# A change to a kernel

A Trainium2 kernel in raw Bass. Each change is traced through the code before it is run; then its result is given, and at the end why.

## The inputs

From the reference program:

~~~python
D_MODEL = 1024
BATCH = 1
SEQ = 2048
DEPTH = 1
D_MIX = D_MODEL
D_GLA = D_MIX // 2
D_CONV = D_MIX - D_GLA
GLA_HEADS = 4
GLA_DV = D_GLA // GLA_HEADS
GLA_DK = GLA_DV // 2
GLA_DQK = GLA_HEADS * GLA_DK
GLA_LOWRANK = 16
GATE_NORMALIZER = 16.0
CHUNK = 64
CONF_KERNEL = 31
CONF_GROUPS = 4
FFN_HIDDEN = 2816
FFN_KERNEL = 3
N_MOD = 6
EPS = 1e-6
SPLITS = (GLA_DQK, 2 * GLA_DQK, 2 * GLA_DQK + D_GLA, 2 * GLA_DQK + 2 * D_GLA,
          2 * GLA_DQK + 2 * D_GLA + GLA_LOWRANK)
IN_COLS = 2 * GLA_DQK + 2 * D_GLA + GLA_LOWRANK + 2 * D_CONV
kernel_name = "hymba_gla_conformer_convffn_adaln"
_drawn_inputs = setup_inputs
def setup_inputs(seed: int = 0) -> dict:
    key = jax.random.key(seed)
    ks = jax.random.split(key, 22)
    def nrm(k, shape, scale):
        return jax.random.normal(k, shape, jnp.float32) * scale
    F2 = 2 * FFN_HIDDEN
    return {
        "x": nrm(ks[0], (BATCH, SEQ, D_MODEL), 1.0),
        "c": nrm(ks[1], (BATCH, D_MODEL), 1.0),
        "ada_w": nrm(ks[2], (DEPTH, D_MODEL, N_MOD * D_MODEL), D_MODEL ** -0.5),
        "ada_b": nrm(ks[3], (DEPTH, N_MOD * D_MODEL), 0.02),
        "norm1_g": 1.0 + nrm(ks[4], (DEPTH, D_MODEL), 0.02),
        "w_in": nrm(ks[5], (DEPTH, D_MODEL, IN_COLS), D_MODEL ** -0.5),
        "w_alpha": nrm(ks[6], (DEPTH, GLA_LOWRANK, GLA_DQK), GLA_LOWRANK ** -0.5),
        "b_alpha": nrm(ks[7], (DEPTH, GLA_DQK), 0.1),
        "gla_norm_g": 1.0 + nrm(ks[8], (DEPTH, GLA_DV), 0.02),
        "conf_dw_w": nrm(ks[9], (DEPTH, CONF_KERNEL, D_CONV), CONF_KERNEL ** -0.5),
        "conf_dw_b": nrm(ks[10], (DEPTH, D_CONV), 0.02),
        "conf_gn_g": 1.0 + nrm(ks[11], (DEPTH, D_CONV), 0.02),
        "conf_gn_b": nrm(ks[12], (DEPTH, D_CONV), 0.02),
        "conf_pw_w": nrm(ks[13], (DEPTH, D_CONV, D_CONV), D_CONV ** -0.5),
        "conf_pw_b": nrm(ks[14], (DEPTH, D_CONV), 0.02),
        "w_out": nrm(ks[15], (DEPTH, D_MIX, D_MODEL), D_MIX ** -0.5),
        "norm2_g": 1.0 + nrm(ks[16], (DEPTH, D_MODEL), 0.02),
        "w_up": nrm(ks[17], (DEPTH, D_MODEL, F2), D_MODEL ** -0.5),
        "ffn_dw_w": nrm(ks[18], (DEPTH, FFN_KERNEL, F2), FFN_KERNEL ** -0.5),
        "ffn_dw_b": nrm(ks[19], (DEPTH, F2), 0.02),
        "w_down": nrm(ks[20], (DEPTH, FFN_HIDDEN, D_MODEL), FFN_HIDDEN ** -0.5),
        "final_g": 1.0 + nrm(ks[21], (D_MODEL,), 0.02),
    }
def setup_inputs(seed=0):
    import zlib
    import numpy as np
    out = dict(_drawn_inputs(seed))
    spreads = {}
    factors = {'norm1_g': 3.88,
     'gla_norm_g': 7.395,
     'conf_dw_b': 27.143,
     'conf_gn_g': 64.0,
     'conf_gn_b': 64.0,
     'conf_pw_b': 57.264,
     'norm2_g': 13.232,
     'ffn_dw_b': 14.087,
     'final_g': 7.694}
    for name, (base, spread) in spreads.items():
        noise = np.random.default_rng([zlib.crc32(name.encode()), seed]).standard_normal(out[name].shape)
        drawn = base * np.exp(spread * noise) if base else spread * noise
        out[name] = __import__('jax').numpy.asarray(drawn.astype(out[name].dtype))
    for name, factor in factors.items():
        out[name] = (out[name] * factor).astype(out[name].dtype)
    return out
~~~

## The kernel

This version passes the check below. Parts that the changes do not touch are left out, as marked.

~~~python
from contextlib import ExitStack
import concourse.bass as bass
from concourse import mybir
F32 = mybir.dt.float32
F32R = mybir.dt.float32r
U8 = mybir.dt.uint8
ALU = mybir.AluOpType
ACT = mybir.ActivationFunctionType
P = 128
SEQ, D = 2048, 1024
KD = D // P
HALF = 1024
NHALF = SEQ // HALF
TT = HALF // P
NB = HALF // 512
CHUNK = 64
NCH = HALF // CHUNK
HEADS, DK, DV = 4, 64, 128
LOWRANK = 16
# ... lines 20 to 22 left out
FH = 2816
HT = FH // P
NG = HT // 2
# ... lines 26 to 32 left out
S_A = 0
# ... lines 34 to 38 left out
S_OUT = 25
S_FFN = 33
NSLAB = S_FFN + 3 * HT
PER = dict(
# ... lines 43 to 50 stand in the diff
    sc_zero=1, sckt_done=TT, sckt_read=TT, kv_done=TT, state_ready=2 * TT, o_done=TT,
    o_sq=8, o_scaled=8, o_ss=4, o_ln=2, o_rstd=4, o_gated=4,
    cent_done=4, cent_sq=4, cent_out=4, var_done=4, gn_ln=4, gn_rstd=4, gn_done=4, gn_silu=4, pwin_hi=4, pwin_lo=4,
    pwout_hi=4, pwout_lo=4, o_hi=4, o_lo=4, y_tr=8, y_added=8,
    gt2_diag=1, gt2_tr=1, gt2_ready=1,
    u_in=2 * HT, conv_half=2 * HT, conv_ready=2 * HT, silu_ready=HT, s_prod=HT, s_hi=HT, s_lo=HT,
    down_done=NG * TT, down_added=NG * TT, final_done=TT,
)
CREDIT = dict(split_done=2, slab_done=3, h_lo=1, conv_ready=4, down_done=8, down_added=1, y_added=1, y_tr=1,
              pwout_lo=1)
def build(nc, x, c, ada_w, ada_b, norm1_g, w_in, w_alpha, b_alpha, gla_norm_g, conf_dw_w, conf_dw_b,
          conf_gn_g, conf_gn_b, conf_pw_w, conf_pw_b, w_out, norm2_g, w_up, ffn_dw_w, ffn_dw_b, w_down,
          final_g, out):
    with ExitStack() as ctx:
        def sb(name, shape, dt=F32):
            return ctx.enter_context(nc.sbuf_tensor(name, shape, dt))
        sem = {n: ctx.enter_context(nc.semaphore(n)) for n in PER}
        once = {n: ctx.enter_context(nc.semaphore(n)) for n in (
            "vec_in", "ident_zero", "ident_ready", "mask_one", "mask_tri", "mask_ready", "ones_set", "center_ready",
            "consts_set", "vec_tr", "vec_ready", "c_in", "c_silu", "mod_acc", "mod_sum", "mod_ready", "scale_ready",
            "alpha_in", "ada_in0", "ada_in1", "ada_in2")}
        def at(name, h, k, passed=0):
            const = h * PER[name] + k + CREDIT.get(name, 0)
            return sem[name], passed + const if const else passed
# ... lines 75 to 78 left out
        resid = sb("resid", [P, TT, D])
# ... lines 80 to 83 left out
        ident = sb("ident", [P, P])
        ones = sb("ones", [P, P])
# ... lines 86 to 90 left out
        mod = sb("mod", [P, 6 * KD])
        scale1 = sb("scale1", [P, KD])
        scale2 = sb("scale2", [P, KD])
# ... lines 94 to 99 stand in the diff
        eps_col = sb("eps_col", [P, 1])
        c_act = sb("c_act", [P, KD])
        def view(at_, n):
            return arena[:, at_:at_ + n]
# ... lines 104 to 106 left out
        q_st = view(6144, 4096).rearrange("p (a t) -> p a t", a=4)
# ... lines 108 to 114 left out
        gn_r = [view(4096 + i * 1024, 1024) for i in range(4)]
        gn_sq = [view(8192 + i * 1024, 1024) for i in range(2)]
        def over(name, at_):
# ... lines 118 to 129 stand in the diff
            return ps[hp][:, j % 2 * 512:j % 2 * 512 + 512].rearrange("p (t d q) -> p d t q", t=2, d=2)
        t_buf = [tmp[:, 0:1024], tmp[:, 1024:2048]]
        hs = [tmp[:, 0:512], tmp[:, 512:1024]]
        junk = tmp[:, 1024:2048]
# ... lines 134 to 136 left out
        ps = [ctx.enter_context(nc.psum_tensor(f"ps{i}", [P, 1024], F32)) for i in range(4)]
# ... lines 138 to 157 left out
            return tmp[:, n * P:(n + 1) * P]
        ADA_N = 256
# ... lines 160 to 184 stand in the diff
                load_ada(n)
            sp.dma_start(vec_rows(0)[0:8, :], rows(norm1_g)).then_inc(once["vec_in"], 16)
            sp.dma_start(vec_rows(0)[8:16, :], rows(norm2_g)).then_inc(once["vec_in"], 16)
            sp.dma_start(vec_rows(0)[16:64, :], rows(ada_b)).then_inc(once["vec_in"], 16)
            sp.dma_start(vec_rows(0)[64:65, :], gla_norm_g).then_inc(once["vec_in"], 16)
            sp.dma_start(vec_rows(0)[65:67, :], rows(b_alpha)).then_inc(once["vec_in"], 16)
            for n, v in enumerate((conf_dw_b, conf_gn_g, conf_gn_b, conf_pw_b)):
                sp.dma_start(vec_rows(0)[67 + 4 * n:71 + 4 * n, :], rows(v)).then_inc(once["vec_in"], 16)
            sp.dma_start(vec_rows(0)[83:127, :], rows(ffn_dw_b)).then_inc(once["vec_in"], 16)
            sp.dma_start(vec_rows(1)[0:124, :], conf_dw_w[0].rearrange("k (a p) -> (k a) p", p=P)).then_inc(once["vec_in"], 16)
# ... lines 195 to 207 left out
            for h in range(NHALF):
# ... lines 209 to 213 left out
                def up(g, s, k):
                    for i in range(4):
                        col = g * 256 + (FH if i % 2 else 0) + (i // 2) * P
                        load(h, s + i, (s + i) % 3, up_v[:, :, bass.ds(col, P)], k)
# ... lines 218 to 220 left out
                up(0, S_FFN, 0)
                with sp.Fori(0, NG // 2) as gg:
                    for b in range(2):
# ... lines 224 to 229 stand in the diff
            nc.gpsimd.memset(ident[:, :], 0.0).then_inc(once["ident_zero"], 1)
            pool.wait_ge(once["ident_zero"], 1)
            nc.gpsimd.affine_select(out=ident[:, :], in_=ident[:, :], compare_op=ALU.not_equal, fill=1.0, base=0,
# ... lines 233 to 242 left out
            def split(h, s, k, kr, n=1024, down=None, downs=0):
                slot = s % 3
                pool.wait_ge(*at(f"raw_in{slot}", h, 16 * (s // 3 + 1), kr * 16))
                r = raw[slot][:, 0:n]
                if down is not None:
                    nc.gpsimd.tensor_tensor(r, r, gt2_row, ALU.mult).then_inc(sem["down_scaled"], 1)
                    pool.wait_ge(*at("down_scaled", h, down + 1, downs))
                pool.wait_ge(*at("slab_done", h, s - 2, k))
                pool.sem_inc(sem["slot_taken"], 1)
                nc.gpsimd.tensor_scalar(w_hi[slot][:, 0:n], r, 1.0, 0.0, ALU.mult, ALU.add).then_inc(sem["split_hi"], 1)
# ... lines 253 to 266 stand in the diff
                        s0 = S_FFN + 4 + 6 * b
                        for i in range(4):
                            split(h, s0 + i, gg * 12, gg * 4)
# ... lines 270 to 276 left out
        def _(pe):
            for n in ("slab_done", "y_tr", "down_done"):
                pe.sem_inc(sem[n], CREDIT[n])
            mm = nc.tensor.matmul
            pe.wait_ge(once["vec_in"], 13 * 16)
            pe.wait_ge(once["ident_ready"], 1)
            for n, r in enumerate((127, 124, 88, 44)):
                last = nc.tensor.transpose(ps[3][:, n * P:n * P + r], vec_rows(n)[0:r, :], ident[0:r, 0:r])
            last.then_inc(once["vec_tr"], 1)
            def mod_sum(first, last):
                for n in range(first, last):
                    pe.wait_ge(once["mod_acc"], KD * (n + 1))
                    for m in range(2):
                        dst, j = (ps[0], 2 * n + m) if n < ADA_1 else (ps[3], 2 * (n - ADA_1) + m)
                        ins = mm(dst[:, j:j + 1], acc_buf(n)[:, m * P:(m + 1) * P], ones[:, 0:1], start=True, stop=True)
                    ins.then_inc(once["mod_sum"], 1)
            pe.wait_ge(once["ones_set"], 1)
            mod_sum(0, ADA_1)
            def norm_transposes(h, w):
# ... lines 296 to 308 stand in the diff
            def pw_in(k):
                return pwin_hi[k // 2][:, k % 2, :], pwin_lo[k // 2][:, k % 2, :]
            def project(dst, slot, K, src=act_in, ready=()):
                wh = w_hi[slot][:, :].rearrange("p (k n) -> p k n", n=P)
                wl = w_lo[slot][:, :].rearrange("p (k n) -> p k n", n=P)
# ... lines 314 to 321 stand in the diff
                        last = mm(dst[:, cols], wl[:, k, :], hi[:, cols], start=False, stop=(k == K - 1))
                last.then_inc(sem["slab_done"], 1)
            def slab(h, s, ready=()):
                pe.wait_ge(*at("split_done", h, s + 1))
                pe.wait_ge(*at(pf(s)[0], h, pf(s)[1]))
                if S_PW <= s < S_OUT:
                    project(ps[s % 2], s % 3, 4, src=pw_in)
                else:
                    project(ps[s % 2], s % 3, KD, ready=ready)
            def turn(src, dst, done):
                for t in range(TT):
                    last = nc.tensor.transpose(dst[:, t * P:(t + 1) * P], src[:, t * P:(t + 1) * P], ident[:, :])
# ... lines 334 to 408 left out
            def o_squares(h, head):
                if head < 2:
                    pe.wait_ge(*at("cent_out", h, head + 3))
                    pe.wait_ge(*at("o_sq", h, 8))
# ... lines 413 to 423 stand in the diff
                for tt in range(TT):
                    pe.wait_ge(*at("down_added", h, g0 * TT + tt - 1, g * TT))
                    tok = slice(tt * P, (tt + 1) * P)
                    for nb in range(2):
                        dst = ps[2 + tt % 2][:, nb * 512:(nb + 1) * 512]
                        cols = slice(nb * 512, (nb + 1) * 512)
                        for b in range(2):
# ... lines 431 to 433 left out
                            last = mm(dst, s_lo[par][:, b, tok], wh[:, cols], start=False, stop=(b == 1))
                            if (tt, nb, b) == (TT - 1, 1, 0):
                                last.then_inc(sem["slab_done"], 1)
                    last.then_inc(sem["down_done"], 1)
# ... lines 438 to 446 stand in the diff
                for a in range(2):
                    for nb in range(NB):
                        cols = slice(nb * 512, nb * 512 + 512)
                        last = mm(ps[2 + a][:, cols], alpha[:, a * P:(a + 1) * P], a_lr[0:LOWRANK, cols],
                                  start=True, stop=True)
                last.then_inc(sem["z_done"], 1)
# ... lines 453 to 483 left out
                o_squares(h, 3)
                slab(h, S_PW + 2)
# ... lines 486 to 505 stand in the diff
                        for b in range(2):
                            up(h, S_FFN + 4 + 6 * p + 2 * b, gg * 12, gg * 4, 2 * p + 2 + b)
                        down(h, S_FFN + 8 + 6 * p, gg * 12, p, gg * 2, p)
                down(h, NSLAB - 2, 0, (NG - 1) % 2, 0, NG - 1)
        @block.scalar
# ... lines 511 to 523 stand in the diff
            A(fw[:, 0:88], ps[3][:, 2 * P:2 * P + 88], ACT.Copy)
# ... lines 525 to 540 stand in the diff
                    act.wait_ge(*at("norm_tr", h, w * 16 + j + 1))
                    act.wait_ge(*at("h_lo", h, w * 16 + j - 1))
                    A(hs[j % 2], ps[2 + j % 4 // 2][:, j % 2 * 512:j % 2 * 512 + 512], ACT.Identity,
                      scale=scale[:, k:k + 1], bias=mod[:, shift + k:shift + k + 1]).then_inc(sem["hs_ready"], 1)
            def free(s, ins):
                ins.then_inc(sem[pf(s)[0]], 1)
            def sigmoid(h, i):
                s = S_U + 2 * i
                act.wait_ge(*at("slab_done", h, s + 1))
                if i >= 2:
# ... lines 551 to 563 stand in the diff
                    A(q_in[:, a, :], ps[2 + a][:, :], ACT.Abs, bias=b)
                    ins = A(k_in[:, a, :], ps[2 + a][:, :], ACT.Identity, bias=b)
                ins.then_inc(sem["z_read"], 1)
                act.wait_ge(*at("z_read", h, 1))
                A(q_in, q_in, ACT.Exp, scale=-1.0).then_inc(sem["z_exp"], 1)
                act.wait_ge(*at("z_exp", h, 1))
                A(q_in, q_in, ACT.Ln, bias=1.0).then_inc(sem["zl_ready"], 1)
# ... lines 571 to 573 left out
                A(k_in, k_out, ACT.Exp, scale=-1.0 / GATE).then_inc(sem["ref_exp"], 1)
# ... lines 575 to 581 left out
                A(cum, cum, ACT.Exp, scale=1.0 / GATE).then_inc(sem["exps_ready"], 1)
                sigmoid(h, 2)
                sigmoid(h, 3)
                def v_ready(i):
                    act.wait_ge(*at("v_tr", h, i + 1))
                    A(v_tok[:, :, i * DV:(i + 1) * DV], ps[2 + i % 2][:, :].rearrange("p (t c) -> p t c", t=TT),
                      ACT.Copy).then_inc(sem["v_ready"], 1)
                act.wait_ge(*at("u_split", h, 8))
                for i in range(4):
                    s = S_V + i
                    act.wait_ge(*at("slab_done", h, s + 1))
# ... lines 593 to 598 stand in the diff
                act.wait_ge(*at("qk_in", h, 4))
                free(S_G, A(gate[:, 0, :], ps[S_G % 2][:, :], ACT.Silu))
                v_ready(3)
                for i in range(1, 4):
                    act.wait_ge(*at("slab_done", h, S_G + i + 1))
                    free(S_G + i, A(gate[:, i, :], ps[(S_G + i) % 2][:, :], ACT.Silu))
                for j in range(TT // 2):
                    act.wait_ge(*at("o_done", h, 2 * j + 2))
                    for hp in range(2):
                        A((k_in if hp else q_in)[:, :, j * 2 * P:(j + 1) * 2 * P].rearrange("p d (t q) -> p d t q", t=2),
                          o_bank(hp, j), ACT.Square).then_inc(sem["o_sq"], 1)
# ... lines 610 to 638 left out
                for i in range(4):
                    act.wait_ge(*at("gn_ln", h, i + 1))
                    A(gn_r[i], gn_r[i], ACT.Exp, scale=-0.5).then_inc(sem["gn_rstd"], 1)
                for i in range(4):
                    act.wait_ge(*at("gn_done", h, i + 1))
                    A(conv_buf[i][:, 0:HALF], conv_buf[i][:, 0:HALF], ACT.Silu, scale=vecs[:, V_GG + i:V_GG + i + 1],
                      bias=vecs[:, V_GB + i:V_GB + i + 1]).then_inc(sem["gn_silu"], 1)
                o_rstd(0)
                pw_out(0)
                pw_out(1)
                o_rstd(2)
# ... lines 650 to 670 stand in the diff
                        act.wait_ge(*at("conv_ready", h, 2 * (b - 2) + i + 1, ht * 2))
                        act.wait_ge(*at("s_lo", h, b, ht))
                        n = ht + (b + HT * i)
                        u, src = u_buf[b % 2][i], ps[0 if i else 1]
                        A(u[:, 0:2], ffn_halo[:, bass.ds(n, 1), :].rearrange("p a t -> p (a t)"), ACT.Copy).then_inc(sem["u_in"], 1)
                        act.wait_ge(*at("u_in", h, 2 * b + i + 1, ht * 2))
                        A(u[:, 2:UB], src[:, :], ACT.Copy)
                        A(ffn_halo[:, bass.ds(n, 1), :].rearrange("p a t -> p (a t)"), src[:, HALF - 2:HALF], ACT.Copy)
                        A(c_buf[i], src[:, :], ACT.Identity, scale=fw[:, bass.ds(n + 4 * HT, 1)],
# ... lines 680 to 697 stand in the diff
            for n in ("h_lo", "conv_ready", "down_added", "y_added", "pwout_lo"):
                dve.sem_inc(sem[n], CREDIT[n])
            V.memset(ones[:, :], 1.0 / P).then_inc(once["ones_set"], 1)
# ... lines 701 to 703 left out
            V.memset(eps_col[:, :], EPS).then_inc(once["consts_set"], 1)
            dve.wait_ge(once["ident_ready"], 1)
            dve.wait_ge(once["ones_set"], 1)
            V.tensor_tensor(center[:, :], ident[:, :], ones[:, :], ALU.subtract).then_inc(once["center_ready"], 1)
            def mod_acc(first, last):
                for n in range(first, last):
# ... lines 710 to 713 left out
                    dve.wait_ge(once[f"ada_in{n % 3}"], 16 * (n // 3 + 1))
                    buf, acc = ada_buf(n), acc_buf(n)
                    for k in range(KD):
                        if k == 0:
                            ins = V.tensor_scalar(acc, buf[:, k, :], c_act[:, k:k + 1], None, ALU.mult)
                        else:
# ... lines 720 to 730 stand in the diff
                V.tensor_tensor(lo, src, hi.bitcast(F32), ALU.subtract).then_inc(sem[name + "_lo"], 1)
            def split_norm(h, w):
                for j in range(16):
                    blk, k = j // 8, j % 8
                    cols = slice(blk * 512, blk * 512 + 512)
                    dve.wait_ge(*at("hs_ready", h, w * 16 + j + 1))
                    split(h, act_hi[:, k, cols], act_lo[:, k, cols], hs[j % 2], "h", w * 16 + j + 1)
            def mod_ready(first, src, scale, col, gain):
# ... lines 739 to 743 left out
                V.scalar_tensor_tensor(scale[:, :], mod[:, col:col + 8], 1.0, vecs[:, gain:gain + 8], ALU.add, ALU.mult)\
                    .then_inc(once["scale_ready"], 1)
# ... lines 746 to 755 stand in the diff
                    dve.wait_ge(once["mask_ready"], 1)
# ... lines 757 to 762 stand in the diff
                dve.wait_ge(*at("slab_done", h, S_A + 1))
                V.tensor_copy(a_lr[0:LOWRANK, :], ps[0][0:LOWRANK, :]).then_inc(sem["pfree0"], 1)
                if h == 0:
                    mod_acc(ADA_1 + 2, ADA_1 + 4)
                dve.wait_ge(*at("mask_set", h, 2))
# ... lines 768 to 773 stand in the diff
                dve.wait_ge(*at("cum_ready", h, 1))
                cum_c = cum.rearrange("p a (c t) -> p (a c) t", t=CHUNK)
                out_c = k_out.rearrange("p a (c t) -> p (a c) t", t=CHUNK)
# ... lines 777 to 782 stand in the diff
                def glu(i):
                    s = S_U + 2 * i + 1
                    buf = conv_buf[i + 1]
                    V.tensor_copy(buf[:, 0:HALO], conv_halo[:, i, :])
                    dve.wait_ge(*at("slab_done", h, s + 1))
# ... lines 788 to 793 left out
                def taps(first, last):
                    for n in range(first, last):
                        i, k = n // TAPS, n % TAPS
                        dst = conv_buf[i][:, 0:HALF]
                        src = conv_buf[i + 1][:, k:k + HALF]
# ... lines 799 to 806 left out
                def queries(a):
# ... lines 808 to 811 left out
                    for hd in range(2):
                        d = slice(64 * hd, 64 * hd + 64)
                        ins = V.scalar_tensor_tensor(q_st[d, 2 * a + hd, :], q[d, :], DK ** -0.5, cum[d, a, :],
                                                     ALU.mult, ALU.mult)
                    ins.then_inc(sem["qk_in"], 1)
                    dve.wait_ge(*at("qk_in", h, a + 1))
                    dve.sem_inc(sem[pf(s)[0]], 1)
                def keys(a):
                    s = S_QK + 2 + a
                    dve.wait_ge(*at("slab_done", h, s + 1))
                    V.tensor_tensor(k_in[:, a, :], ps[s % 2][:, :], k_in[:, a, :], ALU.mult)
# ... lines 823 to 829 stand in the diff
                        mod_acc(ADA_1 + (4, 6, 8, 12)[i], ADA_1 + (6, 8, 12, 16)[i])
                    if i < 3:
                        taps(cut[i], cut[i + 1])
                dve.wait_ge(*at("exps_ready", h, 1))
                taps(cut[3], cut[4])
# ... lines 835 to 844 stand in the diff
                taps(cut[5], cut[6])
                keys(0)
# ... lines 847 to 921 left out
                gate_o(3)
                split_o(2)
# ... lines 924 to 943 stand in the diff
                        V.tensor_tensor(resid[:, tt, :], ps[2 + tt % 2][:, :], resid[:, tt, :], ALU.add)\
# ... lines 945 to 950 stand in the diff
                        V.scalar_tensor_tensor(c_buf[i], u[:, 1:1 + HALF], fw[:, bass.ds(n + 2 * HT, 1)], c_buf[i],
                                               ALU.mult, ALU.add).then_inc(sem["conv_half"], 1)
                        dve.wait_ge(*at("conv_half", h, 2 * b + i + 1, ht * 2))
# ... lines 954 to 965 stand in the diff
                    par, bb = g0 % 2, b % 2
                    split(h, s_hi[par][:, bb, :], s_lo[par][:, bb, :], c_buf[1], "s", b + 1, ht)
# ... lines 968 to 970 left out
                    hidden(0, b, 0, 0)
                with dve.Fori(0, NG // 2) as gg:
# ... lines 973 to 984 stand in the diff
def kernel(**inputs):
# ... lines 986 to 999 left out
~~~

## The check

Each version is built for the chip and then run in the instruction-level simulator with its race detector on. The run must end, and the outputs must be finite and agree with the reference within bounds. A version can fail by a data race, a semaphore race, a deadlock, NaN or inf, wrong values, a read of memory that it has not written, or a refusal by the build. The simulator fills memory that was never written with NaN and refuses most reads of bytes that still belong to an earlier tile. The race detector takes semaphore waits and drains, with what follows from them, as order. Queue order serves between TensorE's matmuls and transposes, except in the row-tile case below; on another engine it does not order a compute instruction's write after an earlier compute instruction's read, whatever the distance. It also counts as data races, when nothing orders them, two engines on one PSUM bank and 32-partition quadrant, reads included; two matmuls from different row tiles of one tiling mode into one bank and quadrant; and two Pool instructions in which different Q7 cores both read or both write the same 16 partitions, the cores being counted from each operand's start partition. A wait on an engine's compute instruction covers its earlier compute instructions. Most reads of SBUF or PSUM bytes last written under another tensor's name are refused, padding included.

## Change 1, to the kernel above

~~~diff
--- before.py
+++ after.py
@@ -43,8 +43,9 @@
     raw_in0=16 * NSLAB // 3, raw_in1=16 * NSLAB // 3, raw_in2=16 * NSLAB // 3,
     slot_taken=NSLAB, split_hi=NSLAB, split_done=NSLAB, down_scaled=HT, slab_done=NSLAB,
     pfree0=17 + HT, pfree1=16 + HT,
-    x_in=64, x_again=64, fg_in=16, out_stored=16 * TT,
-    sumsq=3 * TT, ln_done=3, rstd_ready=3, xh_ready=2 * TT, norm_tr=32, hs_ready=32, h_hi=32, h_lo=32,
+    x_in0=16, x_in1=16, x_in2=16, x_in3=16, x_again=64, fg_in=16, out_stored=16 * (TT - 2), cum_stored=16 * 2,
+    sumsq=3 * TT, sum_all=1, ln_done=3, rstd_ready=3, xh_ready=TT, xh_pool=TT,
+    final_sq=TT, final_ln=2, final_rstd=2, norm_tr=32, hs_ready=32, h_hi=32, h_lo=32,
     z_done=1, z_read=1, z_exp=1, zl_ready=1, mask_set=2, log_decay=1, cum_ready=1, ref_ready=1, ref_exp=1,
     last_ready=1, decay_ready=1, exps_ready=1, u_split=8, conv_tap=4 * TAPS,
     v_tr=4, v_ready=4, qk_in=4,
@@ -94,6 +95,7 @@
         alpha = sb("alpha", [LOWRANK, 256])
         c_col = sb("c_col", [P, KD])
         stat = sb("stat", [P, 2 * TT])
+        fstat = sb("fstat", [P, 2 * TT])
         decay = sb("decay", [P, 2, NCH])
         conv_halo = sb("conv_halo", [P, 4, HALO])
         ffn_halo = sb("ffn_halo", [P, 2 * HT, 2])
@@ -118,12 +120,13 @@
             return nc.alloc_sbuf_tensor_at(name, [P, 2, HALF], F32R, offset=arena_at + 4 * at_)
         pwin_hi = [over("pwin_hi0", 0), over("pwin_hi1", 6144)]
         pwin_lo = [over("pwin_lo0", 4096), over("pwin_lo1", 8192)]
-        xhat = view(0, 8192).rearrange("p (a t) -> p a t", a=TT)
         UB = 1026
+        s_at = 4 * UB + 3072
+        xhat = [view(t * D if t < 6 else s_at + 4096 + (t - 6) * D, D) for t in range(TT)]
+        final_row = view(s_at + 4096 + 2048, D)
         u_buf = [[view((2 * b + i) * UB, UB) for i in range(2)] for b in range(2)]
         c_buf = [view(4 * UB + i * 1024, 1024) for i in range(2)]
         gt2_row = view(4 * UB + 2048, 1024)
-        s_at = 4 * UB + 3072
         s_hi = [over(f"s_hi{g}", s_at + 4096 * g) for g in range(2)]
         s_lo = [over(f"s_lo{g}", s_at + 4096 * g + 2048) for g in range(2)]
         def o_bank(hp, j):
@@ -160,25 +163,31 @@
         ADA_1, ADA_ALL = 2 * D // ADA_N, 6 * D // ADA_N
         def ada_buf(n):
             if n < ADA_1:
-                buf = view(8192 + n % 3 * 2048, 2048)
+                buf = view((6144, 8192, 13320)[n % 3], 2048)
             else:
                 t = (0, 2, 6)[n % 3]
                 buf = resid[:, t:t + 2, :].rearrange("p a b -> p (a b)")
             return buf.rearrange("p (k n) -> p k n", k=KD)
         def acc_buf(n):
             if n < ADA_1:
-                at_ = 14336 + n % 4 * ADA_N
+                at_ = 10240 + n % 4 * ADA_N
             else:
                 at_ = (7168, 9216)[n % 8 // 4] + n % 4 * ADA_N
             return view(at_, ADA_N)
+        EARLY = 6 * P
+        def final_order(h):
+            return (4, 5, 6, 7, 0, 1, 2, 3) if h < NHALF - 1 else tuple(range(TT))
+        def store(eng, h):
+            for n, t in enumerate(final_order(h)):
+                eng.wait_ge(*at("final_done", h, n + 1))
+                eng.dma_start(out[0].rearrange("(a p) d -> p a d", p=P)[:, h * TT + t:h * TT + t + 1, :],
+                              resid[:, t:t + 1, :]).then_inc(sem["cum_stored" if t in (4, 5) else "out_stored"], 16)
         @block.sync
         def _(sp):
             sp.dma_start(c_col[:, :], c.rearrange("o (p k) -> (o p) k", p=P)).then_inc(once["c_in"], 16)
             ada_v = ada2.rearrange("(p k) n -> p k n", p=P)
             def load_ada(n):
-                if n == ADA_1:
-                    sp.wait_ge(*at("xh_ready", 0, TT))
-                if n >= 3 and not ADA_1 <= n < ADA_1 + 3:
+                if n >= 3:
                     sp.wait_ge(once["mod_acc"], KD * (n - 2))
                 sp.dma_start(ada_buf(n), ada_v[:, :, n * ADA_N:(n + 1) * ADA_N]).then_inc(once[f"ada_in{n % 3}"], 16)
             for n in range(3):
@@ -224,6 +233,9 @@
                         up(gg * 2 + (b + 1), S_FFN + 4 + 6 * b, gg * 12)
                         down(gg * 2 + b, S_FFN + 8 + 6 * b, gg * 12)
                 down(NG - 1, NSLAB - 2, 0)
+            store(sp, NHALF - 1)
+            sp.wait_ge(sem["out_stored"], NHALF * PER["out_stored"])
+            sp.wait_ge(sem["cum_stored"], NHALF * PER["cum_stored"])
         @block.gpsimd
         def _(pool):
             pool.sem_inc(sem["split_done"], CREDIT["split_done"])
@@ -253,14 +265,22 @@
                 pool.wait_ge(*at("split_hi", h, s + 1, k))
                 nc.gpsimd.tensor_tensor(w_lo[slot][:, 0:n], r, w_hi[slot][:, 0:n].bitcast(F32), ALU.subtract)\
                     .then_inc(sem["split_done"], 1)
+            def normed(h, w):
+                pool.wait_ge(*at("rstd_ready", h, 3 if w else 2))
+                for t in range(4, TT):
+                    nc.gpsimd.tensor_scalar(xhat[t], resid[:, t, :] if w else xhat[t], stat[:, TT + t:TT + t + 1], None,
+                                            ALU.mult).then_inc(sem["xh_pool"], 1)
             for h in range(NHALF):
+                normed(h, 0)
                 with pool.Fori(0, S_PW // 3) as j:
                     for i in range(3):
                         split(h, i, j * 3, j)
                 for s in range(S_PW, S_FFN):
                     split(h, s, 0, 0, n=512 if s < S_OUT else 1024)
-                for s in range(S_FFN, S_FFN + 4):
+                for s in range(S_FFN, S_FFN + 3):
                     split(h, s, 0, 0)
+                normed(h, 1)
+                split(h, S_FFN + 3, 0, 0)
                 pool.wait_ge(*at("gt2_ready", h, 1))
                 with pool.Fori(0, NG // 2) as gg:
                     for b in range(2):
@@ -296,13 +316,13 @@
                 for j in range(16):
                     blk, k = j // 8, j % 8
                     if k == 0:
-                        pe.wait_ge(*at("xh_ready", h, w * TT + 4 * blk + 4))
+                        pe.wait_ge(*at("xh_pool" if blk else "xh_ready", h, w * 4 + 4))
                     if j >= 4:
                         pe.wait_ge(*at("hs_ready", h, w * 16 + j - 3))
                     dst = ps[2 + j % 4 // 2][:, j % 2 * 512:j % 2 * 512 + 512]
                     for t in range(4):
                         last = nc.tensor.transpose(dst[:, t * P:(t + 1) * P],
-                                                   xhat[:, 4 * blk + t, k * P:(k + 1) * P], ident[:, :])
+                                                   xhat[4 * blk + t][:, k * P:(k + 1) * P], ident[:, :])
                     last.then_inc(sem["norm_tr"], 1)
             def act_in(k):
                 return act_hi[:, k, :], act_lo[:, k, :]
@@ -314,8 +334,8 @@
                 for nb in range(NB):
                     cols = slice(nb * 512, nb * 512 + 512)
                     for k in range(K):
-                        if nb == 0 and k in ready:
-                            pe.wait_ge(*ready[k])
+                        if (nb, k) in ready:
+                            pe.wait_ge(*ready[nb, k])
                         hi, lo = src(k)
                         mm(dst[:, cols], wh[:, k, :], hi[:, cols], start=(k == 0), stop=False)
                         mm(dst[:, cols], wh[:, k, :], lo[:, cols], start=False, stop=False)
@@ -413,11 +433,13 @@
                 else:
                     pe.wait_ge(*at("o_gated", h, head - 1))
                 over_partitions(ps[2 + head % 2], ones, (q_in if head < 2 else k_in)[:, head % 2, :], "o_ss")
-            def up(h, s, k, ht, b):
+            def normed_ready(h, w):
+                return {(nb, 0): at("h_lo", h, w * 16 + 8 * nb + 8) for nb in range(NB)}
+            def up(h, s, k, ht, b, ready=()):
                 for i in range(2):
                     pe.wait_ge(*at("split_done", h, s + i + 1, k))
                     pe.wait_ge(*at("pfree0" if i else "pfree1", h, (17 if i else 16) + b, ht))
-                    project(ps[0 if i else 1], (s + i) % 3, KD)
+                    project(ps[0 if i else 1], (s + i) % 3, KD, ready=() if i else ready)
             def down(h, s, k, par, g, g0):
                 pe.wait_ge(*at("split_done", h, s + 2, k))
                 pe.wait_ge(*at("s_lo", h, 2 * g0 + 2, g * 2))
@@ -438,9 +460,10 @@
                 pe.wait_ge(*at("down_done", h, g0 * TT + TT, g * TT))
                 pe.sem_inc(sem["slab_done"], 1)
             for h in range(NHALF):
+                if h:
+                    pe.wait_ge(*at("down_added", h - 1, NG * TT))
                 norm_transposes(h, 0)
-                pe.wait_ge(*at("h_lo", h, 16))
-                slab(h, S_A)
+                slab(h, S_A, ready=normed_ready(h, 0))
                 slab(h, S_U)
                 pe.wait_ge(once["alpha_in"], 16)
                 pe.wait_ge(*at("pfree0", h, 1))
@@ -486,20 +509,19 @@
                 slab(h, S_PW + 3)
                 pe.wait_ge(*at("o_lo", h, 4))
                 for s in range(S_OUT, S_FFN):
-                    slab(h, s, ready={4: at("pwout_lo", h, 3), 7: at("pwout_lo", h, 4)} if s == S_OUT else ())
+                    slab(h, s, ready={(0, 4): at("pwout_lo", h, 3), (0, 7): at("pwout_lo", h, 4)} if s == S_OUT else ())
                     if s > S_OUT:
                         turn_y(h, s - S_OUT - 1)
                 turn_y(h, 7)
                 norm_transposes(h, 1)
-                pe.wait_ge(*at("h_lo", h, 32))
+                up(h, S_FFN, 0, 0, 0, ready=normed_ready(h, 1))
                 pe.wait_ge(*at("gt2_diag", h, 1))
                 pe.wait_ge(*at("hs_ready", h, 32))
                 for nb in range(2):
-                    last = mm(ps[3][:, nb * 512:nb * 512 + 512], ones[:, :], c_buf[0][:, nb * 512:nb * 512 + 512],
+                    last = mm(ps[3][:, nb * 512:nb * 512 + 512], ones[:, :], gt2_row[:, nb * 512:nb * 512 + 512],
                               start=True, stop=True)
                 last.then_inc(sem["gt2_tr"], 1)
-                for b in range(2):
-                    up(h, S_FFN + 2 * b, 0, 0, b)
+                up(h, S_FFN + 2, 0, 0, 1)
                 pe.wait_ge(*at("gt2_ready", h, 1))
                 with pe.Fori(0, NG // 2) as gg:
                     for p in range(2):
@@ -511,13 +533,15 @@
         def _(act):
             A = nc.scalar.activation
             x_t = x[0].rearrange("(a p) d -> p a d", p=P)
-            def load_x(h, name="x_in"):
+            def load_x(h):
                 for n in range(4):
-                    act.dma_start(resid[:, 2 * n:2 * n + 2, :], x_t[:, h * TT + 2 * n:h * TT + 2 * n + 2, :])\
-                        .then_inc(sem[name], 16)
-            load_x(0)
+                    if h == 0:
+                        act.wait_ge(once[f"ada_in{n % 3}"], 16 * (n // 3 + 1))
+                    dst = view(2 * n * D if n < 3 else s_at + 4096, 2 * D).rearrange("p (a d) -> p a d", a=2)
+                    act.dma_start(dst, x_t[:, h * TT + 2 * n:h * TT + 2 * n + 2, :]).then_inc(sem[f"x_in{n}"], 16)
             act.wait_ge(once["c_in"], 16)
             A(c_act[:, :], c_col[:, :], ACT.Silu).then_inc(once["c_silu"], 1)
+            load_x(0)
             act.wait_ge(once["vec_tr"], 1)
             A(vecs[:, :], ps[3][:, 0:127], ACT.Copy)
             A(cw[:, :], ps[3][:, P:P + 124], ACT.Copy)
@@ -525,16 +549,38 @@
             A(fw[:, 88:132], ps[3][:, 3 * P:3 * P + 44], ACT.Copy).then_inc(once["vec_ready"], 1)
             act.wait_ge(once["vec_ready"], 1)
             act.wait_ge(once["consts_set"], 1)
-            def rstd(h, w, src, k):
-                act.wait_ge(*at(src, h, k))
-                for t in range(TT):
-                    if t:
-                        act.wait_ge(*at("sumsq", h, w * TT + t))
-                    A(junk, resid[:, t, :], ACT.Square, accum_out=stat[:, t:t + 1]).then_inc(sem["sumsq"], 1)
-                act.wait_ge(*at("sumsq", h, w * TT + TT))
-                A(stat[:, TT:2 * TT], stat[:, 0:TT], ACT.Ln, bias=eps_col[:, 0:1], scale=1.0 / D).then_inc(sem["ln_done"], 1)
-                act.wait_ge(*at("ln_done", h, w + 1))
-                A(stat[:, TT:2 * TT], stat[:, TT:2 * TT], ACT.Exp, scale=-0.5).then_inc(sem["rstd_ready"], 1)
+            def squares(h, w, tiles):
+                for t in tiles:
+                    n = w * TT + t
+                    if n:
+                        act.wait_ge(*at("sumsq", h, n))
+                    if w == 0 and t % 2 == 0:
+                        act.wait_ge(*at(f"x_in{t // 2}", h, 16))
+                    dst = (junk, t_buf[1][:, 0:EARLY], t_buf[0][:, 0:D - EARLY])[w]
+                    src = (xhat[t], resid[:, t, 0:EARLY], resid[:, t, EARLY:D])[w]
+                    A(dst, src, ACT.Square, accum_out=stat[:, w // 2 * TT + t:w // 2 * TT + t + 1]).then_inc(sem["sumsq"], 1)
+            def rstd(h, n, cols, source):
+                act.wait_ge(*source)
+                lo, hi = cols
+                A(stat[:, TT + lo:TT + hi], stat[:, lo:hi], ACT.Ln, bias=eps_col[:, 0:1], scale=1.0 / D).then_inc(sem["ln_done"], 1)
+                act.wait_ge(*at("ln_done", h, n))
+                A(stat[:, TT + lo:TT + hi], stat[:, TT + lo:TT + hi], ACT.Exp, scale=-0.5).then_inc(sem["rstd_ready"], 1)
+            def x_rstd(h):
+                for b in range(2):
+                    squares(h, 0, range(4 * b, 4 * b + 4))
+                    rstd(h, b + 1, (4 * b, 4 * b + 4), at("sumsq", h, 4 * b + 4))
+            def final_rstd(h):
+                for b in range(2):
+                    for t in range(4 * b, 4 * b + 4):
+                        act.wait_ge(*at("down_added", h, (NG - 1) * TT + t + 1))
+                        if t:
+                            act.wait_ge(*at("final_sq", h, t))
+                        A(junk, resid[:, t, :], ACT.Square, accum_out=fstat[:, t:t + 1]).then_inc(sem["final_sq"], 1)
+                    act.wait_ge(*at("final_sq", h, 4 * b + 4))
+                    r = fstat[:, TT + 4 * b:TT + 4 * b + 4]
+                    A(r, fstat[:, 4 * b:4 * b + 4], ACT.Ln, bias=eps_col[:, 0:1], scale=1.0 / D).then_inc(sem["final_ln"], 1)
+                    act.wait_ge(*at("final_ln", h, b + 1))
+                    A(r, r, ACT.Exp, scale=-0.5).then_inc(sem["final_rstd"], 1)
             def modulate(h, w, scale, shift):
                 for j in range(16):
                     k = j % 8
@@ -551,13 +597,14 @@
                     act.wait_ge(*at("u_split", h, 2 * i - 3))
                 free(s, A(t_buf[i % 2], ps[s % 2][:, :], ACT.Sigmoid))
             for h in range(NHALF):
-                if h:
-                    act.wait_ge(*at("out_stored", h, 0))
-                    load_x(h)
-                rstd(h, 0, "x_in", 64)
+                if h == 0:
+                    x_rstd(0)
                 act.wait_ge(once["scale_ready"], 1)
                 act.wait_ge(once["mask_ready"], 1)
                 modulate(h, 0, scale1, 0)
+                if h:
+                    final_rstd(h - 1)
+                    store(act, h - 1)
                 act.wait_ge(*at("z_done", h, 1))
                 for a in range(2):
                     b = vecs[:, V_BA + a:V_BA + a + 1]
@@ -593,6 +640,8 @@
                     if i >= 2:
                         act.wait_ge(*at("v_tr", h, i - 1))
                     free(s, A(t_buf[i % 2], ps[s % 2][:, :], ACT.Copy))
+                    if i == 1:
+                        act.wait_ge(*at("out_stored", h, 0))
                     if i:
                         v_ready(i - 1)
                 act.wait_ge(*at("slab_done", h, S_G + 1))
@@ -650,21 +699,25 @@
                 pw_out(2)
                 pw_out(3)
                 act.wait_ge(*at("o_lo", h, 4))
-                load_x(h, "x_again")
+                for n in range(4):
+                    act.dma_start(resid[:, 2 * n:2 * n + 2, :], x_t[:, h * TT + 2 * n:h * TT + 2 * n + 2, :])\
+                        .then_inc(sem["x_again"], 16)
                 act.wait_ge(once["scale_ready"], 2)
                 act.wait_ge(*at("pwout_lo", h, 4))
                 for m in range(KD):
                     s = S_OUT + m
                     act.wait_ge(*at("slab_done", h, s + 1))
                     act.wait_ge(*at("y_tr", h, m - 1))
+                    if m == KD - 1:
+                        act.wait_ge(*at("sumsq", h, 2 * TT))
                     free(s, A(t_buf[m % 2], ps[s % 2][:, :], ACT.Copy, scale=mod[:, 16 + m:17 + m]))
-                act.wait_ge(*at("y_tr", h, 8))
-                rstd(h, 1, "y_added", 8)
+                    if m == KD - 2:
+                        act.wait_ge(*at("y_added", h, EARLY // P))
+                        squares(h, 1, range(TT))
+                act.wait_ge(*at("y_added", h, KD))
+                squares(h, 2, range(TT))
+                rstd(h, 3, (0, TT), at("sum_all", h, 1))
                 modulate(h, 1, scale2, 24)
-                act.wait_ge(*at("h_lo", h, 32))
-                act.dma_start(t_buf[0], final_g.partition_broadcast(P)).then_inc(sem["fg_in"], 16)
-                act.wait_ge(*at("gt2_tr", h, 1))
-                A(gt2_row, ps[3][:, :], ACT.Copy).then_inc(sem["gt2_ready"], 1)
                 def conv_in(s, k, ht, b):
                     for i in range(2):
                         act.wait_ge(*at("slab_done", h, s + i + 1, k))
@@ -680,18 +733,23 @@
                           bias=vecs[:, bass.ds(n + V_FB, 1)]).then_inc(sem["pfree0" if i else "pfree1"], 1)
                     act.wait_ge(*at("conv_ready", h, 2 * b + 1, ht * 2))
                     A(c_buf[0], c_buf[0], ACT.Silu).then_inc(sem["silu_ready"], 1)
-                for b in range(2):
-                    conv_in(S_FFN + 2 * b, 0, 0, b)
+                conv_in(S_FFN, 0, 0, 0)
+                act.wait_ge(*at("gt2_tr", h, 1))
+                A(gt2_row, ps[3][:, :], ACT.Copy).then_inc(sem["gt2_ready"], 1)
+                conv_in(S_FFN + 2, 0, 0, 1)
                 with act.Fori(0, NG // 2) as gg:
                     for p in range(2):
                         for b in range(2):
                             conv_in(S_FFN + 4 + 6 * p + 2 * b, gg * 12, gg * 4, 2 * p + 2 + b)
-                rstd(h, 2, "down_added", NG * TT)
-                out_t = out[0].rearrange("(a p) d -> p a d", p=P)
-                for t in range(TT):
-                    act.wait_ge(*at("final_done", h, t + 1))
-                    act.dma_start(out_t[:, h * TT + t:h * TT + t + 1, :], resid[:, t:t + 1, :]).then_inc(sem["out_stored"], 16)
-            act.wait_ge(sem["out_stored"], NHALF * PER["out_stored"])
+                act.wait_ge(*at("s_lo", h, HT))
+                act.wait_ge(*at("down_done", h, (NG - 1) * TT))
+                if h < NHALF - 1:
+                    load_x(h + 1)
+                act.dma_start(final_row, final_g.partition_broadcast(P)).then_inc(sem["fg_in"], 16)
+                if h < NHALF - 1:
+                    x_rstd(h + 1)
+                else:
+                    final_rstd(h)
         @block.vector
         def _(dve):
             V = nc.vector
@@ -720,11 +778,16 @@
                             dve.wait_ge(once["mod_acc"], KD * n + k)
                             ins = V.scalar_tensor_tensor(acc, buf[:, k, :], c_act[:, k:k + 1], acc, ALU.mult, ALU.add)
                         ins.then_inc(once["mod_acc"], 1)
-            def normed(h, w):
-                dve.wait_ge(*at("rstd_ready", h, w + 1))
-                for t in range(TT):
-                    V.tensor_scalar(xhat[:, t, :], resid[:, t, :], stat[:, TT + t:TT + t + 1], None, ALU.mult)\
-                        .then_inc(sem["xh_ready"], 1)
+            def normed(h, w, t):
+                dve.wait_ge(*at("rstd_ready", h, 3 if w else 1))
+                V.tensor_scalar(xhat[t], resid[:, t, :] if w else xhat[t], stat[:, TT + t:TT + t + 1], None, ALU.mult)\
+                    .then_inc(sem["xh_ready"], 1)
+            def final_scale(h, tiles):
+                dve.wait_ge(*at("fg_in", h, 16))
+                for t in tiles:
+                    dve.wait_ge(*at("final_rstd", h, t // 4 + 1))
+                    V.scalar_tensor_tensor(resid[:, t, :], resid[:, t, :], fstat[:, TT + t:TT + t + 1], final_row,
+                                           ALU.mult, ALU.mult).then_inc(sem["final_done"], 1)
             def split(h, hi, lo, src, name, n, passed=0):
                 V.tensor_copy(hi, src).then_inc(sem[name + "_hi"], 1)
                 dve.wait_ge(*at(name + "_hi", h, n, passed))
@@ -746,10 +809,9 @@
             dve.wait_ge(once["c_silu"], 1)
             mod_acc(0, ADA_1)
             for h in range(NHALF):
-                if h:
-                    dve.wait_ge(*at("slab_done", h, 0))
-                normed(h, 0)
                 if h == 0:
+                    for t in range(4):
+                        normed(0, 0, t)
                     dve.wait_ge(once["vec_ready"], 1)
                     dve.wait_ge(once["mod_sum"], ADA_1)
                     mod_ready(0, ps[0][:, 0:2 * ADA_1], scale1, 8, V_G1)
@@ -757,6 +819,8 @@
                 split_norm(h, 0)
                 if h == 0:
                     mod_acc(ADA_1, ADA_1 + 2)
+                else:
+                    final_scale(h - 1, final_order(h - 1))
                 V.memset(scanmask, 1.0).then_inc(sem["mask_set"], 1)
                 dve.wait_ge(*at("mask_set", h, 1))
                 V.memset(scanmask[:, 0:HALF:CHUNK], 0.0).then_inc(sem["mask_set"], 1)
@@ -768,6 +832,8 @@
                 dve.wait_ge(*at("zl_ready", h, 1))
                 V.scalar_tensor_tensor(k_in, k_in, 0.0, q_in, ALU.min, ALU.subtract).then_inc(sem["log_decay"], 1)
                 dve.wait_ge(*at("log_decay", h, 1))
+                if h:
+                    dve.wait_ge(*at("cum_stored", h, 0))
                 for a in range(2):
                     ins = V.tensor_tensor_scan(cum[:, a, :], scanmask, k_in[:, a, :], 0.0, ALU.mult, ALU.add)
                 ins.then_inc(sem["cum_ready"], 1)
@@ -777,6 +843,11 @@
                 shape = [P, 2 * NCH, CHUNK]
                 V.tensor_tensor(out_c, cum_c, cum_c[:, :, CHUNK // 2 - 1:CHUNK // 2].to_broadcast(shape), ALU.subtract)\
                     .then_inc(sem["ref_ready"], 1)
+                def zero_rows(head):
+                    rest = slice(0, 64) if head % 2 else slice(64, 128)
+                    V.memset(q_st[rest, head, :], 0.0)
+                for head in (0, 2) if h == 0 else range(HEADS):
+                    zero_rows(head)
                 dve.wait_ge(*at("ref_exp", h, 1))
                 V.tensor_tensor(out_c, cum_c[:, :, CHUNK - 1:CHUNK].to_broadcast(shape), cum_c, ALU.subtract)\
                     .then_inc(sem["last_ready"], 1)
@@ -823,7 +894,7 @@
                     V.tensor_tensor(k_out[:, a, :], ps[s % 2][:, :], k_out[:, a, :], ALU.mult).then_inc(sem["qk_in"], 1)
                     dve.wait_ge(*at("qk_in", h, a + 3))
                     dve.sem_inc(sem[pf(s)[0]], 1)
-                cut = (0, 12, 24, 32, 32, 38, 45, 52) if h == 0 else (0, 15, 31, 46, 53, 59, 66, 73)
+                cut = (0, 8, 18, 26, 26, 30, 36, 42) if h == 0 else (0, 10, 25, 40, 46, 51, 57, 63)
                 for i in range(4):
                     glu(i)
                     if h == 0:
@@ -835,10 +906,8 @@
                 if h == 0:
                     dve.wait_ge(once["mod_sum"], ADA_ALL)
                     mod_ready(2 * ADA_1, ps[3][:, 0:2 * (ADA_ALL - ADA_1)], scale2, 32, V_G2)
-                V.memset(q_st[64:128, 0, :], 0.0)
-                V.memset(q_st[64:128, 2, :], 0.0)
-                V.memset(q_st[0:64, 1, :], 0.0)
-                V.memset(q_st[0:64, 3, :], 0.0)
+                    for head in (1, 3):
+                        zero_rows(head)
                 queries(0)
                 taps(cut[4], cut[5])
                 queries(1)
@@ -924,20 +993,22 @@
                 split_pwout(2)
                 split_o(3)
                 split_pwout(3)
+                for m in range(KD):
+                    ins = V.tensor_scalar(gt2_row[:, m * P:(m + 1) * P], ident[:, :], mod[:, 40 + m:41 + m], float(P),
+                                          ALU.mult, ALU.mult)
+                ins.then_inc(sem["gt2_diag"], 1)
                 dve.wait_ge(*at("x_again", h, 64))
                 for m in range(KD):
                     dve.wait_ge(*at("y_tr", h, m + 1))
                     col = resid[:, :, m * P:(m + 1) * P]
                     V.tensor_tensor(col, ps[2 + m % 2][:, :].rearrange("p (t c) -> p t c", t=TT), col, ALU.add)\
                         .then_inc(sem["y_added"], 1)
-                normed(h, 1)
+                dve.wait_ge(*at("sumsq", h, 3 * TT))
+                V.tensor_tensor(stat[:, 0:TT], stat[:, 0:TT], stat[:, TT:2 * TT], ALU.add).then_inc(sem["sum_all"], 1)
+                for t in range(4):
+                    normed(h, 1, t)
                 dve.wait_ge(*at("slab_done", h, S_FFN))
                 split_norm(h, 1)
-                dve.wait_ge(*at("norm_tr", h, 32))
-                for m in range(KD):
-                    ins = V.tensor_scalar(c_buf[0][:, m * P:(m + 1) * P], ident[:, :], mod[:, 40 + m:41 + m], float(P),
-                                          ALU.mult, ALU.mult)
-                ins.then_inc(sem["gt2_diag"], 1)
                 def add_down(g, g0, first=0, last=TT):
                     for tt in range(first, last):
                         dve.wait_ge(*at("down_done", h, g0 * TT + tt + 1, g * TT))
@@ -945,6 +1016,8 @@
                             .then_inc(sem["down_added"], 1)
                 def hidden(ht, b, g, g0, adds=False):
                     for i in range(2):
+                        if adds and i:
+                            add_down(g, g0 - 1, 0, 1)
                         dve.wait_ge(*at("pfree0" if i else "pfree1", h, (18 if i else 17) + b, ht))
                         n = ht + (b + HT * i)
                         u = u_buf[b % 2][i]
@@ -954,12 +1027,12 @@
                         V.scalar_tensor_tensor(c_buf[i], u[:, 0:HALF], fw[:, bass.ds(n, 1)], c_buf[i],
                                                ALU.mult, ALU.add).then_inc(sem["conv_ready"], 1)
                     if adds:
-                        add_down(g, g0 - 1, 0, 1)
+                        add_down(g, g0 - 1, 1, 2)
                     dve.wait_ge(*at("conv_ready", h, 2 * b + 2, ht * 2))
                     dve.wait_ge(*at("silu_ready", h, b + 1, ht))
                     V.tensor_tensor(c_buf[1], c_buf[0], c_buf[1], ALU.mult).then_inc(sem["s_prod"], 1)
                     if adds:
-                        add_down(g, g0 - 1, 1, 3)
+                        add_down(g, g0 - 1, 2, 3)
                     dve.wait_ge(*at("s_prod", h, b + 1, ht))
                     if g0:
                         dve.wait_ge(*at("down_done", h, (g0 - 1) * TT, g * TT))
@@ -973,12 +1046,12 @@
                     for p in range(2):
                         for b in range(2):
                             hidden(gg * 4, 2 * p + 2 + b, gg * 2, p + 1, adds=(b == 1))
-                add_down(0, NG - 1)
-                dve.wait_ge(*at("fg_in", h, 16))
-                dve.wait_ge(*at("rstd_ready", h, 3))
-                for t in range(TT):
-                    V.scalar_tensor_tensor(resid[:, t, :], resid[:, t, :], stat[:, TT + t:TT + t + 1], t_buf[0],
-                                           ALU.mult, ALU.mult).then_inc(sem["final_done"], 1)
+                for tt in range(TT):
+                    add_down(0, NG - 1, tt, tt + 1)
+                    if h < NHALF - 1 and 3 <= tt < 7:
+                        normed(h + 1, 0, tt - 3)
+                if h == NHALF - 1:
+                    final_scale(h, final_order(h))
 _INS = ["x", "c", "ada_w", "ada_b", "norm1_g", "w_in", "w_alpha", "b_alpha", "gla_norm_g", "conf_dw_w", "conf_dw_b",
         "conf_gn_g", "conf_gn_b", "conf_pw_w", "conf_pw_b", "w_out", "norm2_g", "w_up", "ffn_dw_w", "ffn_dw_b",
         "w_down", "final_g"]
~~~

### Trace

1. Hunks in order.
- PER: `x_in` becomes `x_in0..3`; stores split into `out_stored` (6 tiles) and `cum_stored` (tiles 4, 5); new `sum_all`, `xh_pool`, `final_*`.
- `fstat` added, 64 bytes per partition.
- `xhat` becomes eight arena tiles; `final_row` is new.
- Ada and acc buffers move; `final_order` and `store` added; the `xh_ready` wait leaves `load_ada`.
- SP stores half 1. Pool normalises tiles 4–7.
- PE: waits per (nb, k), early first `up`, gt2 diagonal read from `gt2_row`.
- Act: x loaded into `xhat`, squares in parts, final rstd of half 0 deferred into half 1, `conv_in` reordered.
- DVE: `normed` per tile, `final_scale`, early `zero_rows`, new `cut`, moved diagonal, finer `add_down`.

2. Arena map in floats: `s_at` = 4104+3072 = 7176.
- xhat[0..5] 0–6144; xhat[6,7] 11272–13320; `final_row` 13320–14344.
- u_buf 0–4104; c_buf 4104–6152; gt2_row 6152–7176.
- s_hi0/s_lo0 7176–11272; s_hi1/s_lo1 11272–15368.
- Early ada 6144, 8192 and 13320, 2048 each; early acc 10240–11264.

Early ada, acc and xhat are disjoint. The top, 15368, is where s_lo1 already ended; the arena declaration is left out.

3. Start-up. Does `load_x(0)` block? n=3 waits `ada_in0` at 32, meaning ada 0 and ada 3. Ada 3 waits `mod_acc` 8, which needs `c_silu`, and Act now issues the Silu before `load_x(0)`. Ada 6 waits `mod_acc` 32, so it cannot supply those counts. Ada 8 onward goes to `resid`, which no longer holds x, so the dropped `xh_ready` wait protected nothing that remains.

4. Statistics in `stat`. x_rstd squares tiles 0–3, Ln and Exp into columns 8–11, then 4–7 likewise. w=1 writes columns 0–7, w=2 columns 8–15. Are the old column 8–15 readers finished? DVE and Pool `normed` feed `xh_ready`/`xh_pool`, then PE, then `norm_tr`, which Act waits on in `modulate`. DVE adds the halves after `sumsq` 24; `rstd(h, 3, …)` waits `sum_all`, which orders its Ln over DVE's read. Counts per half: rstd_ready 3, ln_done 3, sumsq 24.

5. Scratch in `t_buf`. After m=6 Act waits `y_added` 6, then squares 768 columns into t_buf[1]. That held m=5, read by turn_y(5), which precedes y_added 6. No cycle: turn_y(5) follows slab 6, already done. m=7 waits `sumsq` 16 before refilling t_buf[1]. w=2 uses t_buf[0] after y_added 8, hence after turn_y(6) read it. DVE's later additions touch columns 768 and up, so the first squares read other bytes.

6. Second norm and Pool order. Pool places `normed(h, 1)` after split S_FFN+2, which waits only for S_FFN slabs. Split S_FFN+3 needs the first up slab, which needs xh_pool, already issued. The wait (0,0) asks for 24 h_lo, (1,0) for 32, matching the blk-major `split_norm`. Tiles written under the arena name are read under it.

7. gt2 diagonal at 6152–7176, now before the y additions. Could pwin_hi1 (6144–8192) still be read? split_pwout(3) follows the last PW slab through Act. Its own and split_o's sources are in left-out lines; Act's `pwout_lo` 4 wait before filling t_buf suggests t_buf for the former. The first `up` touches ps[0] and ps[1]; the diagonal matmul writes ps[3] after hs_ready 32. `conv_in` b=0 overwrites xhat only after slab_done, and PE order puts the transposes earlier. Act overwrites gt2_row after gt2_tr.

8. FFN trips. In `hidden`, b=1, i=1, DVE adds tile 0 of group g0−1 before waiting pfree0. Can PE reach that down? Its two ups need frees from the preceding block, whose `conv_in` waits an s_lo earlier still; the down needs the previous group's s_lo. Nothing depends on the current second branch. Tiles then go 0, 1, 2, and PE tile 2 requires only tile 0 added. The remaining tiles sit in left-out lines; the printed ranges still end at 3.

9. End of half 0. NG=11, the last group is 10 with par 0. Act waits s_lo 22 and down_done 80: c_buf and u_buf are read, and group 9 has released s_hi1/s_lo1. The loads hit 0–6144 and 11272–13320, final_row 13320; group 10 reads 7176–11272 only. DVE interleaves normed(1,0,0..3) at tt 3..6; its rstd_ready needs no further down_added. The removed `slab_done` wait guarded act_hi: DVE has waited group 10's down_done, later on PE than every up. The Trainium skill states matmuls complete in program order.

10. Deferred final norm in half 1. PE waits all down_added before transposing into ps[2]/ps[3]. After modulate Act squares resid, waiting down_added 80+t+1, and fills fstat. DVE, after split_norm, waits fg_in 16 and final_rstd 2 for tile 4 first. `store` waits final_done n+1 in the same order. No cycle: Act needs h_lo from split_norm, which DVE finishes first. fstat's next writer follows Act's final_done waits.

11. Does anything overwrite resid before the stores? cum waits `cum_stored` 32, exactly tiles 4 and 5; v_ready waits `out_stored` 96, six tiles. Other aliases are left out, but in half 0 ada loads occupy resid 0–3 and 6–7 until the glu loop ends, so k_in, q_in, k_out and conv_buf cannot live there. For h=0 the `out_stored` threshold is 0 and the `cum_stored` wait is skipped.

12. `final_row` against `V.memset(scanmask, 1.0)` right after `final_scale`: a DVE write after a DVE read with no wait would race if they overlapped. scanmask's address is left out. The acc slots 7168 and 9216 inside q_st suggest it lies elsewhere, though this is inference. Later conv_buf writes follow the cum_stored wait, whose stores follow final_done.

13. `zero_rows`. h=0 clears heads 0 and 2 (6144–7168, 8192–9216); the remaining ada partials use 7168–8192 and 9216–10240, heads 1 and 3, cleared after mod_sum 24. It follows cum_ready, so scanmask is dead. Half 1 clears all four after group 10's reads and Pool's gt2_row reads, both behind down_done. The cuts only shrink; h=1's 25–40 runs after glu(2), so its sources exist.

14. Output. SP stores half 1 in tile order, then waits 2·96 and 2·32, matching 12 and 4 DMAs. Pool's new tensor_scalar is SBUF only, all partitions, and its chain to the x DMA runs through rstd_ready.

15. Weighing. No printed line fails. The riskiest new access is load_x(1) over u_buf, c_buf and s_hi1 while group 10 runs; `act.wait_ge(*at("down_done", h, (NG - 1) * TT))` with the s_lo wait closes it. Remaining risk is a data race through an unseen alias, scanmask or a diagonal neighbour. A pass is forecast.

Verdict before the run: it passes the check (chance of passing: 80 in 100).

### Result

The version passed the check.

## Why change 1 passed

A near version failed with a semaphore race:

~~~text
SemaphoreRace: SP (I-94) increments semaphore 209:ada_in2 from 32 to 48 and is not ordered after DVE (I-8945)'s wait for it >= 32, which can be met by SP (I-83) (incremented it to 32) and also by this update: on hardware the wait may pass after either.
~~~

From that version to this one:

~~~diff
--- before.py
+++ after.py
@@ -188,5 +188,5 @@
             ada_v = ada2.rearrange("(p k) n -> p k n", p=P)
             def load_ada(n):
-                if n >= 3 and not ADA_1 <= n < ADA_1 + 3:
+                if n >= 3:
                     sp.wait_ge(once["mod_acc"], KD * (n - 2))
                 sp.dma_start(ada_buf(n), ada_v[:, :, n * ADA_N:(n + 1) * ADA_N]).then_inc(once[f"ada_in{n % 3}"], 16)
~~~

The place that could most easily have broken is the first three loads after the early ones, ada 8, 9 and 10 (`ADA_1` is 8). Before the change, `if n == ADA_1:` made SP wait for `xh_ready` at 8. DVE ran `normed(h, 0)` after `mod_acc(0, ADA_1)`, so that wait also put these loads after every early `ada_in` wait, and the exemption `not ADA_1 <= n < ADA_1 + 3` was safe. The change removes the `xh_ready` wait.

The near version kept the exemption. `ada_in2` counts ada 2, 5 and 8. The message's step from 32 to 48 is therefore ada 8, and the earlier increment to 32 is ada 5. The last `load_ada` wait before ada 8 was ada 7's, for `mod_acc` 40, blocks 0 to 4 only. As the message reports, nothing ordered ada 8 after DVE's wait for ada 5.

In this version `if n >= 3:` makes ada 8 wait for `mod_acc` 48. Block 5 is then finished, so DVE has passed its wait at 32. Ada 9 and 10 wait for 56 and 64 in the same way.

The message gives the race rule. The Trainium skill's DMA page gives the reason: with two DMAs in flight on one semaphore, the later one's early increments can fill a count before the earlier data has landed.

On a chip. No chip run of this version is shown, and a pass in the simulator leaves that open.

The trace in hindsight. The forecast was right, but no step closed the risk that the near version shows. Step 3 came nearest and held a false statement: "the dropped `xh_ready` wait protected nothing that remains". That wait also ordered ada 8 to 10 after DVE's early `ada_in` waits; the new `mod_acc` waits of 48, 56 and 64 replace it. The step's argument that ada 6, behind `mod_acc` 32, cannot supply ada 3's count is sound, but it was not carried on to ada 8.

Step 12's last sentence gives too weak a reason: `final_order(0)` puts tiles 4 and 5 first, so the stores behind `cum_stored` follow only `final_done` 1 and 2, not the six later reads of `final_row`. What orders those reads is DVE's own `mask_set` wait, since that memset follows `final_scale` on DVE; its `zl_ready` wait would do so too, since Act issues that Ln after `store` has waited for all eight. Steps 7, 8, 11 and 12 rested partly on left-out lines or inference. The pass settles, for the simulator only, the doubts about unseen aliases, `scanmask` against `final_row`, and the neighbours of the gt2 diagonal.

To carry over. When a wait is removed from a loader whose DMAs share semaphores, check for each later load that some remaining wait places it after the consumer's wait for the previous load on that semaphore, or after the increments that this wait counts, above all where a condition exempts some trips.
